# A change to a kernel

A Trainium2 kernel in raw Bass. Each change is traced through the code before it is run; then its result is given, and at the end why.

## The inputs

From the reference program:

~~~python
D_MODEL = 1024
BATCH = 1
SEQ = 512
DEPTH = 1
MLA_HEADS = 8
MLA_NOPE = 64
MLA_ROPE = 32
MLA_V = 64
MLA_Q_LORA = 512
MLA_KV_LORA = 256
DIL_HEADS = 8
DIL_HEAD_DIM = 64
DIL_PATTERNS = ((128, 1), (512, 4), (2048, 16))
DIL_WIDTH = DIL_HEADS * DIL_HEAD_DIM
MIX_WIDTH = MLA_HEADS * MLA_V + DIL_WIDTH
IN_COLS = MLA_Q_LORA + MLA_KV_LORA + MLA_ROPE + 3 * DIL_WIDTH
SPLITS = (MLA_Q_LORA,
          MLA_Q_LORA + MLA_KV_LORA,
          MLA_Q_LORA + MLA_KV_LORA + MLA_ROPE,
          MLA_Q_LORA + MLA_KV_LORA + MLA_ROPE + DIL_WIDTH,
          MLA_Q_LORA + MLA_KV_LORA + MLA_ROPE + 2 * DIL_WIDTH)
D_FF = 2816
CONV_WIDTH = 3
ROPE_THETA = 10000.0
EPS = 1e-6
Q_BLOCK = 128
NEG_INF = -1e30
DEPTH_2 = 2
MIX_WIDTH_2 = D_MODEL
DA_WIDTH = MIX_WIDTH_2 // 2
SC_WIDTH = MIX_WIDTH_2 // 4
LRU_WIDTH = MIX_WIDTH_2 - DA_WIDTH - SC_WIDTH
DA_HEAD_DIM = 64
DA_HEADS = DA_WIDTH // (2 * DA_HEAD_DIM)
NUM_BUCKETS = 32
MAX_DISTANCE = 128
SUBLN_EPS = 1e-5
SC_KERNEL = 3
def setup_inputs(seed=0):
    out = dict(first_inputs(seed))
    for name, value in second_inputs(seed + 1).items():
        if name != "x":
            out[name + "_2"] = value
    return out
def setup_inputs(seed=0):
    import zlib
    import numpy as np
    out = dict(_drawn_inputs(seed))
    spreads = {}
    factors = {'g_mix_norm': 5.883,
     'g_q_lat': 8.0,
     'g_kv_lat': 3.434,
     'g_mla_q_nope': 8.0,
     'g_mla_q_pe': 8.0,
     'g_mla_k_nope': 8.0,
     'g_mla_k_pe': 8.0,
     'g_dil_q': 8.0,
     'g_dil_k': 8.0,
     'b_conv': 4.054,
     'ffn1_norm_2': 4.244,
     'lam_k1_2': 5.199,
     'lam_k2_2': 8.0,
     'subln_gain_2': 20.081,
     'lru_conv_b_2': 113.392,
     'lru_ba_2': 200.0,
     'lru_bx_2': 200.0,
     'ffn2_norm_2': 6.284,
     'final_norm_2': 20.871,
     'lru_wa_2': 28.008,
     'lru_lambda_2': 25.312,
     'lru_conv_w_2': 8.0,
     'lru_wx_2': 8.0}
    for name, (base, spread) in spreads.items():
        noise = np.random.default_rng([zlib.crc32(name.encode()), seed]).standard_normal(out[name].shape)
        drawn = base * np.exp(spread * noise) if base else spread * noise
        out[name] = __import__('jax').numpy.asarray(drawn.astype(out[name].dtype))
    for name, factor in factors.items():
        out[name] = (out[name] * factor).astype(out[name].dtype)
    return out
~~~

## The kernel

This version passes the check below. Parts that the changes do not touch are left out, as marked.

~~~python
from contextlib import ExitStack
import math
import numpy as np
import concourse.bass as bass
from concourse import mybir
from concourse.alu_op_type import AluOpType as ALU
ACT = mybir.ActivationFunctionType
F32 = mybir.dt.float32
F32R = mybir.dt.float32r
I32 = mybir.dt.int32
P = 128
S = 512
# ... lines 13 to 68 left out
    at, n = {}, 0
# ... lines 70 to 72 left out
        at[name] = n
        n += w
    return at, n
def layer_plan():
    at, n = {}, 0
    for name, w in (("ffn1", 8), ("mix", 8), ("ffn2", 8), ("next", 8), ("subln", 1), ("sc_w", 6), ("lru_w", 8),
                    ("lru_b", 2), ("lambda", 2), ("ba", 2), ("bx", 2), ("lam", 4), ("lam_init", 1),
                    ("sub_scale", 1)):
        at[name] = n
# ... lines 82 to 95 left out
LOG_EXP = "natural_log_exp_and_others"
# ... lines 97 to 113 left out
    def at(self, *step):
        if not self.built:
            return None, 0
        kind, v = self.value[step]
        return self.sems[kind], v
# ... lines 119 to 123 left out
def build(nc, wstream, ada_in, x_in, pos_in, cols_in, layer_in, const_in, strip_in, bucket_in, rel_in, lru_in, y_out):
    scratch = nc.dram_tensor("bias_by_distance", (8, 640), F32, kind="Internal").ap()
    strips_dram = nc.dram_tensor("bias_strips", (8, P, S), F32, kind="Internal").ap()
    with ExitStack() as ctx:
        sig = Signals(nc, ctx)
        inc, land, at = sig.inc, sig.land, sig.at
        top = [-(-nc.sbuf_base // 64) * 64]
        def place(name, shape, dt=F32, where=None):
            if where is None:
                where = top[0]
                top[0] += -(-int(np.prod(shape[1:])) * 4 // 32) * 32
                assert top[0] <= nc.sbuf_usable_end, name
# ... lines 136 to 142 left out
        big = top[0]
# ... lines 144 to 192 left out
        vtok2 = region("vtok2", 34.5, [P, 4, P])
# ... lines 194 to 209 left out
        def ffn_gain(f, j):
            if f == "c":
                return col("ffn1_0", j)
            return lcol(int(f[1]), "mix" if f[0] == "1" else "next", j)
# ... lines 214 to 243 left out
        def pe_program(pe):
# ... lines 245 to 249 left out
            def unit(u, banks, inputs, parts, order=range(DT), width=P):
                pe.wait_ge(*at("lo", u))
                for kt in order:
                    if inputs:
                        pe.wait_ge(*at(*inputs(kt)))
                    for m in range(2):
                        hi, lo = parts(kt)
                        ins = mm3(bank(banks[m]), u % 2, kt * 2 + m, P, hi, lo, kt == order[0], kt == order[-1])
# ... lines 258 to 366 left out
            def turn(t):
                tile, rows, by, _, _ = source(t)
                n = TURNED.index(t)
                pe.wait_ge(*at("tile", t))
                if t == "pe":
                    pe.wait_ge(*at("turn_by"))
                    pe.wait_ge(*at("lat_lo", "q", 2))
                elif t[0] == "q":
                    pe.wait_ge(*(at("sin", before(TURNED, t, 2)) if n >= 2 else at("lat_lo", "q", 3)))
                b = 6 if t[0] == "z" else 6 + n % 2
                pe.matmul(bank(b, rows), turn_by[by][0:rows, 0:rows], tile, start=True, stop=True).then_inc(*inc("turned_t", "turned_t", t))
            def scale(t, b, *free):
                for step in free:
# ... lines 380 to 399 left out
            for n, t in enumerate(PROJECTED):
                if n + 1 < len(PROJECTED):
                    product(PROJECTED[n + 1])
                if t in TURNED:
                    turn(t)
# ... lines 405 to 417 left out
            def head_scores(h, *free):
                for step in free:
# ... lines 420 to 429 left out
                if h > 0:
                    pe.wait_ge(*at("top", h - 1))
# ... lines 432 to 435 left out
                ins.then_inc(*inc("scores", "scores", h))
            def head_values(h):
                pe.wait_ge(*(at("values_ok", h // 2) if h < 8 else at("tile", ("z", 8 + (h - 8) // 2))))
                pe.wait_ge(*(at("turned", h - 1, 1) if h else at("tile", ("v", 3))))
# ... lines 440 to 442 left out
                ins.then_inc(*inc("values", "values", h))
            def head_turn(h):
                pe.wait_ge(*at("prob", h))
                for b in range(3):
                    if b == 2:
                        pe.wait_ge(*at("turned", h, 0))
                    elif b == 1 and h % 2 == 0:
                        pe.wait_ge(*at("vtok", h))
                    else:
                        pe.wait_ge(*(at("turned", h - 1, 2 - b) if h else at("head", ("k", 6))))
# ... lines 453 to 457 left out
                    ins.then_inc(*inc("turn", "turn", h, b))
            def head_mix(h, *free):
                lo = 64 * (h % 2)
                for step in free:
# ... lines 462 to 464 left out
                for j in (0, 1, 3, 2):
                    pe.wait_ge(*at("turned", h, KAT[j][0]))
                    ins = pe.matmul(ps[lo:lo + 64, 5, P * j:S], vtok[:, j, lo:lo + 64], PT[:, KAT[j][2]:KAT[j][2] + S - P * j],
                                    start=(j == 0), stop=(j == 2))
                ins.then_inc(*inc("mix", "mix", h))
            def z_half(j, half, b, *free):
# ... lines 471 to 473 left out
                for step in free:
# ... lines 475 to 484 left out
            for h in range(8):
                z_half(h, 0, 6, ("sin", ("z", h - 1) if h else ("q", 7)))
                pe.wait_ge(*at("top", h))
# ... lines 488 to 493 left out
                turn(("z", h))
# ... lines 495 to 521 left out
            def wo_rest(c, kts, *free):
                u = N_WO + 2 + c // 4
                pe.wait_ge(*at("lo", u))
                for step in free:
# ... lines 526 to 530 left out
            for h in range(8, HEADS):
                wo_part(h - 8)
                if h < 10:
                    pe.wait_ge(*at("top", h))
# ... lines 535 to 541 left out
                if h == HEADS - 1:
                    pe.wait_ge(*at("out_lo", 13))
                    for c in range(4):
                        wo_rest(c, (0, 1, 2), ("x_part", 7) if c == 3 else ("top", h))
# ... lines 546 to 551 left out
            for c in range(4, 8):
                wo_rest(c, range(4), {4: ("turned", HEADS - 1, 2), 5: ("turned", HEADS - 1, 1), 6: ("out_lo", HEADS - 1), 7: ("head", ("z", 7))}[c])
            pe.wait_ge(*at("added", "wo", DT - 1))
            total(6, "wo")
            def feed_forward(f, a_key, before, root):
# ... lines 557 to 567 left out
                for c in range(4):
                    banks = (2 * (c % 2), 2 * (c % 2) + 1)
# ... lines 570 to 574 left out
                    for part in range(3):
# ... lines 576 to 578 left out
                        for kt in range(n):
# ... lines 580 to 582 left out
                            for m in range(2):
                                ins = mm3(bank(banks[m]), u % 2, kt * 2 + m, P, hhi[:, t, :], hlo[:, t, :], t == 0, t == FT - 1)
                        ins.then_inc(*inc("unit", "unit", u))
            feed_forward("c", "conv", [("x_wo", 0), ("x_wo", 1), ("x_wo", 2), ("x_wo", 4)], False)
            def layer(l):
# ... lines 588 to 597 left out
                def quarter(n):
                    c, m, half = 2 + n // 4, n // 2 % 2, n % 2
                    u = in2[c]
                    if n % 4 == 0:
                        pe.wait_ge(*at("lo", u))
                    if n == 0:
                        pe.wait_ge(*at("total_read", f"in2{l}"))
                    if n % 2 == 0 and n >= 4:
                        pe.wait_ge(*at("z2", l, 2 * IN2_ORDER[c - 1] + m))
                    for kt in range(4 * half, 4 * half + 4):
                        ins = mm3(bank(6 + m), u % 2, kt * 2 + m, P, ahi[:, kt, :], alo[:, kt, :], kt == 0, kt == DT - 1)
                    if n % 4 == 3:
                        ins.then_inc(*inc("unit", "unit", u))
                    elif half:
                        ins.then_inc(*inc("tile_mm", "z2_mm", l, 2 * IN2_ORDER[c] + m))
                def scores(h, m):
                    lo = 64 * m
                    if m == 0:
                        pe.wait_ge(*at("z2", l, h))
                        pe.wait_ge(*at("z2", l, 4 + h))
                    if h == 0 and m == 0:
                        pe.wait_ge(*at("z2", l, 5))
                    else:
                        pe.wait_ge(*at("top2", l, *((h, 0) if m else (h - 1, 1))))
                    for i in Q_ORDER:
                        b, off, _ = QAT[i]
                        ins = pe.matmul(ps[:, b, off:off + P * (i + 1)], z2[lo:lo + 64, h, P * i:P * (i + 1)],
                                        z2[lo:lo + 64, 4 + h, 0:P * (i + 1)], start=True, stop=True)
                    ins.then_inc(*inc("scores", "scores2", l, h, m))
                def values(h, *free):
                    pe.wait_ge(*at("z2", l, 8 + h))
                    for step in free:
                        pe.wait_ge(*at(*step))
# ... lines 631 to 643 stand in the diff
                                    src, to = QAT[i][2] + P * j, KAT[j][1] + P * (i - j)
                                    ins = pe.transpose(ps[:, (3, 4, 3)[b], to:to + P], EE[h % 2][0][:, src:src + P], C("ident"))
                        ins.then_inc(*inc("turn", "turn2", l, h, b))
                def mix(h):
                    pe.wait_ge(*at("vtok2", l, h))
                    if h > 0:
                        pe.wait_ge(*at("mixed_lo", l, h - 1))
                    for i in range(4):
                        if i < 3:
                            pe.wait_ge(*at("turned2", l, h, i))
                        for j in range(i + 1):
                            src = KAT[j][2] + P * (i - j)
                            ins = pe.matmul(ps[:, 5, P * i:P * (i + 1)], PT2[:, src:src + P], vtok2[:, j, :], start=(j == 0), stop=(j == i))
                    ins.then_inc(*inc("mix", "mix2", l, h))
                def features(h):
                    pe.wait_ge(*at("otok", l, h))
                    for i in range(4):
                        ins = pe.transpose(ps[:, 5, P * i:P * (i + 1)], otok[:, P * i:P * (i + 1)], C("ident"))
                    ins.then_inc(*inc("features", "features", l, h))
                def lru_gates(f, *free):
                    pe.wait_ge(*at("lru_x", l, f))
                    pe.wait_ge(*at("bd", LAYERS - 1))
                    for step in free:
                        pe.wait_ge(*at(*step))
                    pe.matmul(bank(3), bd[l][:, f, :], W[0][:], start=True, stop=True).then_inc(*inc("gate_mm", "gate_mm", l, f, 0))
                    pe.matmul(bank(4), bd[l][:, 2 + f, :], W[0][:], start=True, stop=True).then_inc(*inc("gate_mm", "gate_mm", l, f, 1))
                def out_part(c):
                    u = UNIT[f"wout{l}", c // 4]
                    pe.wait_ge(*at("lo", u))
                    pe.wait_ge(*(at("x_part2", l, c - 2) if c >= 2 else at("z2", l, 20 + c)))
                    for kt in range(4):
                        if c == 0:
                            pe.wait_ge(*at("mixed_lo", l, 4 + kt))
                        ins = mm3(bank(6 + c % 2), u % 2, wo_block(c, kt), P, *mixed_parts(4 + kt), kt == 0, kt == 3)
                    ins.then_inc(*(inc("unit", "unit", u) if c % 4 == 3 else inc("tile_mm", "out_part", l, c)))
                def out_rest(c):
                    u = UNIT[f"wout{l}", 2 + c // 4]
                    pe.wait_ge(*at("lo", u))
                    if c >= 4:
                        pe.wait_ge(*at(f"x_wout{l}", c - 4))
                    for kt in range(4):
                        if c == 0:
                            pe.wait_ge(*at("mixed_lo", l, kt))
                        ins = mm3(bank(c % 4), u % 2, wo_block(c, kt), P, *mixed_parts(kt), kt == 0, kt == 3)
                    if c % 2:
                        ins.then_inc(*(inc("unit", "unit", u) if c % 4 == 3 else inc("tile_mm", "out_rest", l, c)))
                quarter(0)
                scores(0, 0)
                quarter(1)
                quarter(2)
                scores(0, 1)
                quarter(3)
# ... lines 696 to 737 stand in the diff
                lru_gates(1, ("vtok2", l, 2))
                quarter(28)
# ... lines 740 to 756 stand in the diff
                    out_rest(c)
                feed_forward(f"2{l}", f"2{l}", [(f"x_wout{l}", 4 + n) for n in range(4)], True)
            for l in range(LAYERS):
                layer(l)
            pe.wait_ge(*at("added", "end", DT - 1))
            total(6, "end")
        def act_program(act):
            def split(u):
                act.wait_ge(*at("raw", AT[UNITS[u]]))
                if u >= 2:
                    act.wait_ge(*at("unit", u - 2))
                act.activation(whi[u % 2][:], raw[AT[UNITS[u]] % 2][:], ACT.Copy).then_inc(*inc("hi", "hi", u))
            def root(b, key):
                act.wait_ge(*at("total", key))
                act.activation(rstd[:], bank(b), ACT.Sqrt, bias=EPS, scale=1.0 / D).then_inc(*inc("total_read", "total_read", key))
            def residual(name, gain, sum_key, banks_done, j0=0):
                for m in range(2):
                    j = j0 + m
                    act.wait_ge(*at(name, j))
                    if gain:
                        if j == 0 and banks_done:
                            act.wait_ge(*at(*banks_done))
                        act.activation(ahi[:, j, :], x[:, j, :], ACT.Copy, scale=gain(j)).then_inc(*inc("a_hi", "a_hi", sum_key, j))
                for m in range(2):
                    j = j0 + m
                    act.wait_ge(*(at("added", sum_key, j - 2) if j >= 2 else at("clear", sum_key)))
                    act.activation(sq[m][:], x[:, j, :], ACT.Square).then_inc(*inc("x_sq", "x_sq", sum_key, j))
            def modulated(key, g, sh):
                for j in range(DT):
                    act.wait_ge(*at("scaled", key, j))
# ... lines 787 to 806 left out
            for l in range(LAYERS):
                act.dma_start(bd[l][:], lru_in[l]).then_inc(*land("d_bd", "bd", l))
# ... lines 809 to 868 left out
            def z_out(j, b):
                u = UNIT["z", 6 + j - j % 2]
                act.wait_ge(*(at("unit", u) if j % 2 else at("z_mm", j)))
                if j < 8:
                    act.activation((zq if j < 4 else zk)[:, j % 4, :], bank(b), ACT.Copy)
                    squares(("z", j), P, b)
                else:
                    act.activation(zv[:, j - 8, :], bank(b), ACT.Copy).then_inc(*inc("tile", "tile", ("z", j)))
# ... lines 877 to 896 left out
            def head_exp(h):
                act.wait_ge(*at("top", h))
# ... lines 899 to 902 left out
                ins.then_inc(*inc("exp", "exp", h))
            def head_values(h):
                act.wait_ge(*at("values", h))
                if h:
                    act.wait_ge(*at("mix", h - 1))
                act.activation(vtok[:], ps[:, 4, :].rearrange("p (j d) -> p j d", j=4), ACT.Copy).then_inc(*inc("vtok", "vtok", h))
            def head_turned(h):
                if h >= 1:
                    act.wait_ge(*at("mix", h - 1))
                for b, w, to in ((0, 512, 0), (1, 512, 512), (2, 256, 1024)):
                    act.wait_ge(*at("turn", h, b))
                    act.activation(PT[:, to:to + w], ps[:, (3, 4, 3)[b], 0:w], ACT.Copy).then_inc(*inc("turned", "turned", h, b))
            def head_out(h):
                lo = 64 * (h % 2)
                act.wait_ge(*at("mix", h))
                out = mla_out[h // 2][0][lo:lo + 64, :] if h < 8 else ahi[lo:lo + 64, h // 2, :]
                act.activation(out, ps[lo:lo + 64, 5, :], ACT.Copy).then_inc(*inc("out_hi", "out_hi", h))
            head_values(0)
            head_exp(0)
            for h in range(8):
                if h % 2 == 0:
                    split(8 + h // 2)
                z_out(h, 6)
# ... lines 926 to 928 left out
                head_out(h)
# ... lines 930 to 933 left out
            z_out(8, 6)
            z_out(9, 0)
            split(13)
            head_values(8)
            z_out(10, 6)
            head_exp(8)
            z_out(11, 6)
            split(14)
            for h in range(8, HEADS):
# ... lines 943 to 949 left out
                head_out(h)
# ... lines 951 to 997 left out
            def layer(l):
# ... lines 999 to 1002 left out
                act.preload_act_table_set(LOG_EXP)
                split(k + 3)
                def exp(h, m):
                    act.wait_ge(*at("top2", l, h, m))
                    st, e = stat[2 * (h % 2) + m], EE[h % 2][m]
                    for i in Q_ORDER:
                        w = slice(QAT[i][2], QAT[i][2] + P * (i + 1))
                        ins = act.activation(e[:, w], e[:, w], ACT.Exp, bias=st[:, 4 + i:5 + i], accum_out=st[:, 8 + i:9 + i])
                    ins.then_inc(*inc("exp", "exp2", l, h, m))
                def values(h):
                    act.wait_ge(*at("values2", l, h))
                    if h > 0:
                        act.wait_ge(*at("mix2", l, h - 1))
                    act.activation(vtok2[:], ps[:, 4, :].rearrange("p (j d) -> p j d", j=4), ACT.Copy).then_inc(*inc("vtok", "vtok2", l, h))
                def turned(h):
                    if h > 0:
                        act.wait_ge(*at("mix2", l, h - 1))
                    for b, w, to in ((0, 512, 0), (1, 512, 512), (2, 256, 1024)):
                        act.wait_ge(*at("turn2", l, h, b))
                        act.activation(PT2[:, to:to + w], ps[:, (3, 4, 3)[b], 0:w], ACT.Copy).then_inc(*inc("turned", "turned2", l, h, b))
                def sub_square(h):
                    act.wait_ge(*at("mix2", l, h))
                    if h > 0:
                        act.wait_ge(*at("sub_sq", l, h - 1))
                    for i in range(4):
                        ins = act.activation(sq[0][:, P * i:P * (i + 1)], ps[:, 5, P * i:P * (i + 1)], ACT.Square, accum_out=tiny(h, SUM)[:, i:i + 1])
                    ins.then_inc(*inc("sub_sq", "sub_sq", l, h))
                def sub_seed(h):
                    act.wait_ge(*at("sub_mean", l, h))
                    act.activation(tiny(h, LOG), tiny(h, MEAN), ACT.Ln, scale=1.0 / P).then_inc(*inc("sub_seed", "sub_log", l, h))
                    act.wait_ge(*at("sub_log", l, h))
                    act.activation(tiny(h, SEED), tiny(h, LOG), ACT.Exp, scale=-0.5).then_inc(*inc("sub_seed", "sub_seed", l, h))
                def head_out(h):
                    act.wait_ge(*at("features", l, h))
                    act.activation(mixed_parts(h)[0], bank(5), ACT.Copy, scale=lsmall[l][:, 6:7]).then_inc(*inc("mixed_hi", "mixed_hi", l, h))
# ... lines 1038 to 1040 left out
                def lru_in(f):
                    act.wait_ge(*at("z2", l, 12 + f))
                    if f > 0:
                        act.wait_ge(*at("scan", l, f - 1))
                    act.activation(W[0][:], z2[:, 12 + f, :], ACT.Identity, bias=lcol(l, "lru_b", f), scale=lcol(l, "lru_w", 6 + f))\
                        .then_inc(*inc("lru_1", "lru_1", l, f))
                def lru_gates(f):
                    nsp = lsmall[l][:, 22 + f:23 + f]
                    act.preload_act_table(ACT.Sigmoid)
                    act.wait_ge(*at("gate_mm", l, f, 0))
                    act.activation(W[1][:], bank(3), ACT.Sigmoid, bias=lcol(l, "ba", f))
                    act.wait_ge(*at("gate_mm", l, f, 1))
                    act.activation(W[2][:], bank(4), ACT.Sigmoid, bias=lcol(l, "bx", f)).then_inc(*inc("gate_x", "gate_x", l, f))
                    act.wait_ge(*at("gate_x", l, f))
                    act.activation(W[4][:], W[1][:], ACT.Tanh, scale=nsp)
                    act.preload_act_table_set(LOG_EXP)
                    act.activation(W[3][:], W[1][:], ACT.Exp, scale=nsp).then_inc(*inc("tanh", "tanh", l, f))
                def lru_sqrt(f):
                    act.preload_act_table(ACT.Sqrt)
                    act.wait_ge(*at("mult", l, f))
                    act.activation(W[4][:], W[4][:], ACT.Sqrt).then_inc(*inc("lru_sqrt", "lru_sqrt", l, f))
                    act.preload_act_table_set(LOG_EXP)
                def conv_in(f):
                    act.wait_ge(*at("conv_p", l, f))
                    if f > 0:
                        act.wait_ge(*at("mixed", l, 4))
                    act.activation(tmp[1][:], z2[:, 18 + f, :], ACT.Copy, scale=lcol(l, "sc_w", 4 + f)).then_inc(*inc("sc_1", "sc_1", l, f))
                def gelu(f):
                    act.wait_ge(*at("z2", l, 20 + f))
                    if f > 0:
                        act.wait_ge(*at("mixed", l, 6))
                    act.activation(tmp[2][:], z2[:, 20 + f, :], ACT.Gelu_apprx_tanh).then_inc(*inc("gelu", "gelu", l, f))
                exp(0, 0)
# ... lines 1074 to 1128 stand in the diff
                    residual(f"x_wout{l}", lambda j: lcol(l, "ffn2", j), f"2{l}", None, 2 * c)
                    if c in (1, 3):
                        split(k + 15 + c // 2)
                if l + 1 < LAYERS:
                    feed_forward(f"2{l}", f"1{l + 1}", lambda j: ffn_gain(f"2{l}", j), f"2{l}")
                else:
                    feed_forward(f"2{l}", "end", None, f"2{l}")
            for l in range(LAYERS):
                layer(l)
            root(6, "end")
        def dve_program(dve):
            def split(u):
                dve.wait_ge(*at("hi", u))
                s, r = u % 2, AT[UNITS[u]] % 2
                dve.tensor_tensor(wlo[s][:], raw[r][:], whi[s][:].bitcast(F32), ALU.subtract).then_inc(*inc("lo_dve", "lo", u))
            def root(key):
                dve.wait_ge(*at("total_read", key))
                dve.reciprocal(rstd[:], rstd[:]).then_inc(*inc("rstd", "rstd", key))
            def clear(key):
                dve.memset(rstd[:], 0.0).then_inc(*inc("clear", "clear", key))
            def add_square(key, j):
                dve.wait_ge(*at("x_sq", key, j))
                dve.wait_ge(*(at("added", key, j - 1) if j else at("clear", key)))
                dve.tensor_tensor(rstd[:], rstd[:], sq[j % 2][:], ALU.add).then_inc(*inc("added", "added", key, j))
            def residual(step, name, scale, gain, sum_key, j0):
                dve.wait_ge(*at(*step))
                for m in range(2):
                    dve.scalar_tensor_tensor(x[:, j0 + m, :], bank(2 * (j0 // 2 % 2) + m), scale(j0 + m), x[:, j0 + m, :], ALU.mult, ALU.add)\
                        .then_inc(*inc("x", name, j0 + m))
                if gain:
                    for m in range(2):
# ... lines 1160 to 1211 left out
            for l in range(LAYERS):
# ... lines 1213 to 1216 left out
                dve.tensor_tensor(lsmall[l][:, 6:7], lcol(l, "subln"), lcol(l, "sub_scale"), ALU.mult)
# ... lines 1218 to 1354 left out
            def head_top(h):
                dve.wait_ge(*at("scores", h))
                if h in (0, 8):
                    dve.wait_ge(*at("strip", h // 8))
                if h >= 2:
                    dve.wait_ge(*at("turn", h - 2, 2))
# ... lines 1361 to 1368 left out
                dve.tensor_scalar(st[:, 4:8], st[:, 0:4], -1.0, None, ALU.mult).then_inc(*inc("top", "top", h))
            def head_prob(h):
                st = stat[h % 2]
                dve.wait_ge(*at("exp", h))
# ... lines 1373 to 1377 left out
                ins.then_inc(*inc("prob", "prob", h))
            def head_out(h):
                lo = 64 * (h % 2)
                hi = mla_out[h // 2][0][lo:lo + 64, :] if h < 8 else ahi[lo:lo + 64, h // 2, :]
                small_part = mla_out[h // 2][1][lo:lo + 64, :] if h < 8 else alo[lo:lo + 64, h // 2, :]
                dve.wait_ge(*at("out_hi", h))
                dve.tensor_tensor(small_part, ps[lo:lo + 64, 5, :], hi.bitcast(F32), ALU.subtract).then_inc(*inc("out_lo", "out_lo", h))
# ... lines 1385 to 1387 left out
            for h in range(8):
# ... lines 1389 to 1396 left out
                head_out(h)
# ... lines 1398 to 1417 left out
            for h in range(8, HEADS):
# ... lines 1419 to 1430 left out
                head_out(h)
# ... lines 1432 to 1498 left out
            def layer(l):
                feed_forward(f"1{l}", f"in2{l}", f"1{l}")
                k = UNIT[f"in2{l}", IN2_ORDER[0]]
                def z_out(t):
                    n, m = IN2_ORDER.index(t // 2), t % 2
                    if n < 2:
                        dve.wait_ge(*at("unit", k + n))
                    else:
                        dve.wait_ge(*(at("unit", k + n) if m else at("z2_mm", l, t)))
                    dve.tensor_tensor(z2[:, t, :], bank(2 * n + m if n < 2 else 6 + m), rstd[:], ALU.mult).then_inc(*inc("z2", "z2", l, t))
                def top(h, m):
# ... lines 1510 to 1522 left out
                    dve.tensor_scalar(st[:, 4:8], st[:, 0:4], -1.0, None, ALU.mult).then_inc(*inc("top", "top2", l, h, m))
                def prob(h):
# ... lines 1525 to 1538 left out
                    ins.then_inc(*inc("prob", "prob2", l, h))
                def sub_mean(h):
                    dve.wait_ge(*at("sub_sq", l, h))
                    dve.wait_ge(*at("floor", l, h))
                    dve.tensor_tensor(tiny(h, MEAN), tiny(h, SUM), tiny(h, FLOOR), ALU.add).then_inc(*inc("sub_mean", "sub_mean", l, h))
                def sub_scale(h):
                    y = tiny(h, SEED)
                    dve.wait_ge(*at("sub_seed", l, h))
                    dve.tensor_tensor(tiny(h, SQUARE), y, y, ALU.mult).then_inc(*inc("sub_mean", "sub_y2", l, h))
                    dve.wait_ge(*at("sub_y2", l, h))
                    dve.scalar_tensor_tensor(tiny(h, SQUARE), tiny(h, MEAN), -0.5 / P, tiny(h, SQUARE), ALU.mult, ALU.mult)\
                        .then_inc(*inc("sub_mean", "sub_my2", l, h))
                    dve.wait_ge(*at("sub_my2", l, h))
                    dve.scalar_tensor_tensor(tiny(h, SCALE), tiny(h, SQUARE), 1.5, y, ALU.add, ALU.mult).then_inc(*inc("sub_mean", "sub_scale", l, h))
                    dve.wait_ge(*at("sub_scale", l, h))
                    if h > 0:
                        dve.wait_ge(*at("features", l, h - 1))
                    dve.tensor_tensor(otok[:].rearrange("p (i d) -> p i d", i=4), ps[:, 5, :].rearrange("p (i d) -> p i d", i=4),
                                      tiny(h, SCALE).unsqueeze(2).broadcast_to([P, 4, P]), ALU.mult).then_inc(*inc("otok", "otok", l, h))
                def head_out(h):
                    hi, lo = mixed_parts(h)
                    dve.wait_ge(*at("mixed_hi", l, h))
                    dve.scalar_tensor_tensor(lo, bank(5), lsmall[l][:, 6:7], hi.bitcast(F32), ALU.mult, ALU.subtract)\
                        .then_inc(*inc("mixed_lo", "mixed_lo", l, h))
# ... lines 1563 to 1566 left out
                def lru_in(f):
                    dve.wait_ge(*at("lru_1", l, f))
                    for d in range(1, 4):
                        if d > 1:
                            dve.wait_ge(*at("lru_tap", l, f, d - 1))
                        dve.scalar_tensor_tensor(W[0][:, d:], z2[:, 12 + f, 0:S - d], lcol(l, "lru_w", 2 * (3 - d) + f), W[0][:, d:],
                                                 ALU.mult, ALU.add)\
                            .then_inc(*(inc("lru_x", "lru_tap", l, f, d) if d < 3 else inc("lru_x", "lru_x", l, f)))
                def lru_mult(f):
                    r, th = W[1][:], W[4][:]
                    dve.wait_ge(*at("tanh", l, f))
                    dve.tensor_scalar(r, th, -1.0, None, ALU.add).then_inc(*inc("gate_dve", "tanh_1", l, f))
                    dve.wait_ge(*at("tanh_1", l, f))
                    dve.reciprocal(r, r).then_inc(*inc("gate_dve", "tanh_r", l, f))
                    dve.wait_ge(*at("tanh_r", l, f))
                    dve.scalar_tensor_tensor(th, th, 2.0, r, ALU.mult, ALU.mult).then_inc(*inc("gate_dve", "mult_0", l, f))
                    dve.wait_ge(*at("mult_0", l, f))
                    dve.tensor_scalar(th, th, 2.0 ** -116, None, ALU.max).then_inc(*inc("gate_dve", "mult", l, f))
                def lru_scan(f):
                    dve.wait_ge(*at("lru_sqrt", l, f))
                    dve.wait_ge(*at("lru_gx", l, f))
                    dve.tensor_tensor(W[2][:], W[2][:], W[4][:], ALU.mult).then_inc(*inc("scan", "lru_bx", l, f))
                    dve.wait_ge(*at("lru_bx", l, f))
                    dve.tensor_tensor_scan(z2[:, 12 + f, :], W[3][:], W[2][:], 0.0, ALU.mult, ALU.add).then_inc(*inc("scan", "scan", l, f))
                def conv_out(f):
                    dve.wait_ge(*at("sc_1", l, f))
                    for d in range(1, 3):
                        if d > 1:
                            dve.wait_ge(*at("sc_tap", l, f, d - 1))
                        dve.scalar_tensor_tensor(tmp[1][:, d:], z2[:, 18 + f, 0:S - d], lcol(l, "sc_w", 2 * (2 - d) + f), tmp[1][:, d:], ALU.mult, ALU.add)\
                            .then_inc(*inc("sc_tap", "sc_tap", l, f, d))
                    dve.wait_ge(*at("sc_tap", l, f, 2))
                    dve.tensor_tensor(z2[:, 14 + f, :], tmp[1][:], z2[:, 14 + f, :], ALU.mult).then_inc(*inc("mixed", "mixed", l, 4 + f))
                def gated(f):
                    dve.wait_ge(*at("gelu", l, f))
                    dve.wait_ge(*at("scan", l, f))
                    dve.tensor_tensor(z2[:, 12 + f, :], tmp[2][:], z2[:, 12 + f, :], ALU.mult).then_inc(*inc("mixed", "mixed", l, 6 + f))
                def x_part(c):
                    u = UNIT[f"wout{l}", c // 4]
                    dve.wait_ge(*(at("unit", u) if c % 4 == 3 else at("out_part", l, c)))
                    dve.tensor_tensor(x[:, c, :], bank(6 + c % 2), x[:, c, :], ALU.add).then_inc(*inc("x_part", "x_part2", l, c))
                split(k + 2)
                root(f"in2{l}")
                dve.wait_ge(*at("rstd", f"in2{l}"))
                z_out(0)
                z_out(1)
                z_out(4)
                z_out(5)
                split(k + 3)
                top(0, 0)
                z_out(8)
# ... lines 1618 to 1684 stand in the diff
                    x_part(c)
                    if c == 3:
                        split(k + 13)
                split(k + 14)
                for c in range(4):
                    residual(("unit", k + 13 + c // 2) if c % 2 else ("out_rest", l, 2 * c + 1), f"x_wout{l}", lambda j: 1.0,
                             lambda j: lcol(l, "ffn2", j), f"2{l}", 2 * c)
                    if c in (1, 3):
                        split(k + 15 + c // 2)
                feed_forward(f"2{l}", f"1{l + 1}" if l + 1 < LAYERS else "end", f"2{l}")
            for l in range(LAYERS):
                layer(l)
            root("end")
            dve.wait_ge(*at("rstd", "end"))
            for j in range(DT):
                dve.wait_ge(*at("x_sq", "end", j))
                dve.scalar_tensor_tensor(x[:, j, :], x[:, j, :], col("final", j), rstd[:], ALU.mult, ALU.mult).then_inc(*inc("y", "y", j))
        def pool_program(pool):
            pool.memset(small[:, 0:1], 1e-6)
            pool.memset(small[:, 2:3], math.pi / 2)
            pool.memset(small[:, 3:4], 1.0).then_inc(*inc("constants", "smalls"))
            pool.memset(sel[:], 0.0).then_inc(*inc("constants", "sel_clear"))
            pool.memset(own[:], 1.0).then_inc(*inc("constants", "own_clear"))
            pool.wait_ge(*at("own_clear"))
            pool.memset(sel[:, SEL_LQ:SEL_LQ + 16], 1e-6 / 512)
            pool.memset(sel[:, SEL_LKV:SEL_LKV + 8], 1e-6 / 256)
            pool.memset(sel[:, SEL_LKV + 8:SEL_LKV + 10], 1.0 / 256)
            pool.memset(sel[0:64, SEL_Q + 16:SEL_Q + 17], 1.0 / 64)
            pool.memset(sel[0:64, SEL_Z + 16:SEL_Z + 17], 1.0 / 64)
            pool.memset(sel[0:64, SEL_K + 10:SEL_K + 11], 1.0 / 64).then_inc(*inc("constants", "sel_low"))
            pool.wait_ge(*at("sel_low"))
# ... lines 1716 to 1751 left out
            pool.wait_ge(*at("top", 7))
# ... lines 1753 to 1763 left out
            def layer(l):
# ... lines 1765 to 1769 left out
                def lru_gx(f):
                    pool.wait_ge(*at("gate_x", l, f))
# ... lines 1772 to 1915 left out
def kernel(**inputs):
# ... lines 1917 to 1932 left out
    for l in range(LAYERS):
# ... lines 1934 to 1936 left out
        lam_init = 0.8 - 0.6 * math.exp(-0.3 * l)
        layers.append(columns_of(LCOL, NLCOL, {
            "ffn1": v["ffn1_norm_2"][l], "mix": v["mix_norm_2"][l], "ffn2": v["ffn2_norm_2"][l],
# ... lines 1940 to 1942 left out
            "bx": v["lru_bx_2"][l], "lam": lam, "lam_init": np.full(P, lam_init), "sub_scale": np.full(P, 1.0 - lam_init)}))
# ... lines 1944 to 1947 left out
    arrays = {
# ... lines 1949 to 1958 left out
        "lru_in": lru,
# ... lines 1960 to 1969 left out
~~~

## The check

Each version is built for the chip and then run in the instruction-level simulator with its race detector on. The run must end, and the outputs must be finite and agree with the reference within bounds. A version can fail by a data race, a semaphore race, a deadlock, NaN or inf, wrong values, a read of memory that it has not written, or a refusal by the build. The simulator fills memory that was never written with NaN and refuses most reads of bytes that still belong to an earlier tile.

## Change 1, to the kernel above

~~~diff
--- before.py
+++ after.py
@@ -631,13 +631,11 @@
                     for j in range(4):
                         ins = pe.transpose(ps[:, 4, P * j:P * (j + 1)], z2[:, 8 + h, P * j:P * (j + 1)], C("ident"))
                     ins.then_inc(*inc("values", "values2", l, h))
-                def turn(h, *free):
-                    pe.wait_ge(*at("prob2", l, h))
+                def turn(h, banks, *free):
                     for step in free:
                         pe.wait_ge(*at(*step))
-                    for b in range(3):
-                        if b == 2:
-                            pe.wait_ge(*at("turned2", l, h, 0))
+                    for b in banks:
+                        pe.wait_ge(*(at("turned2", l, h, 0) if b == 2 else at("prob2", l, h)))
                         for j in range(4):
                             if KAT[j][0] == b:
                                 for i in range(j, 4):
@@ -696,42 +694,45 @@
                 quarter(4)
                 values(0)
                 quarter(5)
+                quarter(6)
+                turn(0, (0, 1), ("vtok2", l, 0))
                 scores(1, 0)
-                quarter(6)
-                turn(0, ("vtok2", l, 0))
+                turn(0, (2,))
                 quarter(7)
                 quarter(8)
-                scores(1, 1)
                 mix(0)
                 quarter(9)
+                scores(1, 1)
                 quarter(10)
                 quarter(11)
                 features(0)
                 quarter(12)
+                values(1, ("turned2", l, 0, 1))
                 quarter(13)
-                values(1, ("turned2", l, 0, 1))
                 quarter(14)
+                turn(1, (0, 1), ("vtok2", l, 1))
                 scores(2, 0)
+                turn(1, (2,))
                 quarter(15)
-                turn(1, ("vtok2", l, 1))
                 quarter(16)
+                mix(1)
                 quarter(17)
                 scores(2, 1)
-                mix(1)
                 lru_gates(0, ("turned2", l, 1, 2))
                 quarter(18)
                 quarter(19)
+                features(1)
                 quarter(20)
-                features(1)
                 quarter(21)
                 quarter(22)
+                turn(2, (0, 1), ("gate_x", l, 0))
+                scores(3, 0)
+                turn(2, (2,))
                 quarter(23)
-                scores(3, 0)
                 quarter(24)
-                turn(2, ("gate_x", l, 0))
                 quarter(25)
+                scores(3, 1)
                 quarter(26)
-                scores(3, 1)
                 values(2, ("turned2", l, 2, 1))
                 quarter(27)
                 mix(2)
@@ -740,17 +741,18 @@
                 quarter(29)
                 features(2)
                 quarter(30)
+                values(3, ("gate_x", l, 1))
                 quarter(31)
-                values(3, ("gate_x", l, 1))
+                turn(3, (0, 1), ("vtok2", l, 3))
                 quarter(32)
-                turn(3, ("vtok2", l, 3))
+                turn(3, (2,))
                 quarter(33)
+                mix(3)
                 quarter(34)
-                mix(3)
                 quarter(35)
+                features(3)
                 out_part(0)
                 out_part(1)
-                features(3)
                 for c in range(2, DT):
                     out_part(c)
                 for c in range(DT):
@@ -1074,55 +1076,54 @@
                 exp(0, 1)
                 split(k + 4)
                 values(0)
+                turned(0)
                 exp(1, 0)
-                turned(0)
                 split(k + 5)
-                exp(1, 1)
                 sub_square(0)
                 sub_seed(0)
+                exp(1, 1)
                 split(k + 6)
                 head_out(0)
                 values(1)
                 lru_in(0)
+                turned(1)
                 exp(2, 0)
-                turned(1)
                 split(k + 7)
-                exp(2, 1)
                 sub_square(1)
                 sub_seed(1)
+                exp(2, 1)
                 lru_gates(0)
                 split(k + 8)
                 lru_sqrt(0)
                 head_out(1)
+                turned(2)
                 lru_in(1)
                 exp(3, 0)
                 split(k + 9)
-                turned(2)
                 exp(3, 1)
                 values(2)
                 sub_square(2)
-                split(k + 10)
                 sub_seed(2)
                 lru_gates(1)
+                split(k + 10)
+                lru_sqrt(1)
                 head_out(2)
-                lru_sqrt(1)
                 values(3)
+                turned(3)
+                split(k + 11)
                 conv_in(0)
-                split(k + 11)
-                turned(3)
                 conv_in(1)
+                sub_square(3)
+                sub_seed(3)
                 split_mixed(4)
                 split_mixed(5)
                 act.preload_act_table(ACT.Gelu_apprx_tanh)
                 gelu(0)
+                head_out(3)
                 gelu(1)
-                act.preload_act_table_set(LOG_EXP)
                 split_mixed(6)
-                sub_square(3)
                 split_mixed(7)
-                sub_seed(3)
                 split(k + 12)
-                head_out(3)
                 split(k + 13)
                 split(k + 14)
                 for c in range(4):
@@ -1618,67 +1619,67 @@
                 top(0, 1)
                 z_out(9)
                 split(k + 4)
+                z_out(2)
                 prob(0)
-                z_out(2)
                 top(1, 0)
                 z_out(3)
                 split(k + 5)
-                top(1, 1)
                 z_out(6)
                 sub_mean(0)
                 sub_scale(0)
+                top(1, 1)
                 z_out(7)
                 split(k + 6)
                 head_out(0)
+                z_out(12)
                 prob(1)
-                z_out(12)
+                lru_in(0)
                 top(2, 0)
-                lru_in(0)
                 z_out(13)
                 split(k + 7)
                 z_out(14)
-                top(2, 1)
                 sub_mean(1)
                 sub_scale(1)
+                top(2, 1)
+                lru_mult(0)
                 z_out(15)
-                lru_mult(0)
                 split(k + 8)
                 head_out(1)
-                prob(2)
                 lru_scan(0)
                 z_out(16)
+                prob(2)
                 lru_in(1)
+                z_out(17)
                 top(3, 0)
-                z_out(17)
                 split(k + 9)
                 z_out(10)
                 top(3, 1)
                 z_out(11)
                 sub_mean(2)
+                sub_scale(2)
                 split(k + 10)
-                sub_scale(2)
+                lru_mult(1)
+                z_out(18)
+                head_out(2)
                 prob(3)
-                head_out(2)
-                z_out(18)
-                lru_mult(1)
+                lru_scan(1)
                 z_out(19)
-                lru_scan(1)
                 split(k + 11)
                 conv_out(0)
+                conv_out(1)
                 z_out(20)
-                conv_out(1)
+                sub_mean(3)
+                sub_scale(3)
                 split_mixed(4)
                 split_mixed(5)
                 gated(0)
                 z_out(21)
-                sub_mean(3)
+                head_out(3)
                 gated(1)
                 split_mixed(6)
-                sub_scale(3)
                 split_mixed(7)
                 clear(f"2{l}")
                 split(k + 12)
-                head_out(3)
                 x_part(0)
                 x_part(1)
                 for c in range(2, DT):
~~~

### Trace

1. The hunks, in order.
- PE `turn` takes `banks`. `prob2` is waited on for b=0 and 1, `turned2(h,0)` for b=2. It touches PSUM banks 3, 4, 3, EE and kind `turn`.
- PE layer order: `scores(h,0)` goes between turn parts for h=1..3, and `mix`, `scores(h,1)`, `values`, `features` shift. Banks 3, 4, 5, the QAT banks, and 6/7 are touched.
- ACT order: `turned(h)` comes before the next head's exp. `sub_square/sub_seed` moves earlier, `head_out(3)` goes between the gelus, and one `preload_act_table_set(LOG_EXP)` is removed.
- DVE order: `prob`, `top`, `z_out`, `lru_*`, `sub_*` and `head_out(3)` are moved.
No shape, region or operand changes.

2. Does splitting `turn` lose a wait? The free wait runs at the head of the (0,1) call, and `turn(h,(2,))` has none. For b=2, bank 3 needs the ACT read of b=0 finished, which is `turned2(h,0)`. Its EE source was covered by the `prob2(h)` wait earlier on the same PE queue. The wait before b=1 repeats `prob2`. `inc("turn", ..., h, b)` is still issued b=0,1,2 from PE alone, so the counts stay monotone.

3. Banks 3 and 4 along the PE order. Values(0) fills 4, and turn 0 waits `vtok2(0)`. Mix(0) waits `turned2(0,0..2)`, which frees 3. Values(1) into 4 waits `turned2(0,1)`. Turn 1 waits `vtok2(1)`. `lru_gates(0)` waits `turned2(1,2)`, a later increment than (1,1) on ACT, so both banks are free. Turn 2 waits `gate_x(0)`, which follows both sigmoid reads. Values(2) waits `turned2(2,1)`. `lru_gates(1)` waits `vtok2(2)`, and mix(2) has waited `turned2(2,2)`. Values(3) waits `gate_x(1)`, and turn 3 waits `vtok2(3)`. Every handover has its line.

4. Bank 5. Mix(h>0) waits `mixed_lo(h-1)`, and features(h) waits `otok(h)`. `otok` comes after the DVE read, and that read follows `sub_seed`, hence ACT's `sub_sq`. In the new order mix h, features h, mix h+1 holds: mix0, features0, mix1 after quarter 16, features1 after 19, mix2 after 27, features2 after 29, mix3 after 33, features3 after 35. PSUM collisions between ACT and DVE on bank 5 are excluded by the same chain.

5. Score banks. `scores(h,m)` waits the preceding `top2`, unchanged. Scores(1,0) waits `top2(0,1)`, scores(1,1) waits `top2(1,0)`. Inserting it between turn parts touches no bank of 3/4/5 if QAT keeps its banks; that table is left out. Scores already had pending neighbours there: old scores(2,0) lay between values(1) and turn(1), and old scores(1,1) between turn(0) and mix(0).

6. Quarter arithmetic. The DVE order of tiles gives IN2_ORDER as 0,2,4,1,3,6,7,8,5,9,10. So quarters 4-7 make tiles 2,3; 8-11 make 6,7; 12-15 make 12,13; 16-19 make 14,15; 20-23 make 16,17; 24-27 make 10,11; 28-31 make 18,19; 32-35 make 20,21. Quarter 4 waits tile 8, 6 waits 9, 8 waits 2, 16 waits 12, 34 waits 19. ACT split(k+c) waits unit k+c-2.

7. Deadlock, first head. DVE passes split(k+4), whose unit k+2 is quarter 3. `z_out(2)` needs quarter 5, which is before turn 0 on PE, and then prob(0) runs. ACT values(0) releases `vtok2(0)`. PE does turn 0 b=0,1, scores(1,0) (top2(0,1) is done), then b=2 after ACT's first copy. ACT `turned(0)` ends without needing exp(1,0). DVE top(1,0) follows, and z_out(3) needs quarter 7. Z_out(6) needs quarter 9, after mix(0). Sub_scale(0) needs mix(0). Top(1,1) needs scores(1,1), right after quarter 9. This drains.

8. Deadlock, second head. Prob(1) sits behind z_out(12), which needs quarter 13, before turn 1. ACT exp(1,1), head_out(0), values(1) and lru_in(0) need top(1,1), features(0), values2(1) and tile 12, all available before turn 1. DVE z_out(12) waits only `z2_mm`. Scores(2,0) needs tiles 2 and 6 and top2(1,1). Top(2,0) then sits behind lru_in(0), whose ACT half is already done. Z_out(13) needs quarter 15, after turn 1. Good.

9. Middle and third head. `lru_mult(0)` is now before z_out(15). It needs `tanh(0)`, from ACT after exp(2,1) and the gate matmuls, and PE issues those before quarter 18. Z_out(15) needs quarter 19. Prob(2) is now behind lru_scan(0) and z_out(16), the latter needing quarter 21, before turn 2. ACT head_out(1) needs features(1), after quarter 19, before turned(2). ACT lru_in(1) has tile 13 and scan(0). Top(3,0) needs scores(3,0), between the turn 2 parts. Z_out(17) needs quarter 23. Top(3,1) after z_out(10) needs quarter 25 then scores(3,1), the PE order.

10. Suspicion: lru_scan(0) waits `lru_gx(0)` from pool, and prob(2) now follows it. If pool did floor(2), dependent on prob(2), before gx(0), the engines would lock. Pool's order, floor's wait and `conv_p` are left out. The same question concerns scan(1) ahead of z_out(19), should `conv_p(1)` precede gx(1). The printed gx wait is only `gate_x`, signalled earlier in time than either prob(2) or tile 19. No printed line shows a cycle.

11. Tail. Split(k+10) on ACT needs unit k+8 (quarter 27) and follows `lru_gates(1)`, whose matmuls come after mix(2). Features(2) needs sub_scale(2), now before split(k+10) on DVE. Prob(3) follows head_out(2), which needs features(2) after quarter 29. Values(3) needs tile 11, done. Turn 3 completes. `lo(k+10)` for quarter 32 is ready. Mix(3) needs mixed_lo(2). Z_out(20) needs quarter 33. Sub_scale(3) precedes features(3), and PE reaches that after quarter 35. ACT head_out(3) sits after gelu(0), which waits tile 20 only. DVE z_out(21) needs unit k+10, quarter 35. Gelu(1) needs tile 21 and `mixed(6)` from gated(0). Both engines then take mixed order 4,5,3,6,7, and `mixed_hi`/`mixed_lo` stay single-engine sequences. Out_part(0) waits mixed 4..7, none of which waits on out_part.

12. SBUF reuse. PT2 and vtok2 writes wait `mix2(h-1)`. Otok waits `features(h-1)`. W[0] waits `scan(f-1)`, and tmp[1] waits `mixed(4)`. Stat for h+2 is written after prob(h) on DVE: prob(0) before top(2,0), prob(1) before top(3,0). The EE guard inside `top` and region aliases are left out and unedited.

13. Table sets. Could sub_seed(3) meet the wrong set? `lru_sqrt(1)` ends with LOG_EXP, and only Copy and Square intervene before sub_seed(3), which is now ahead of the Gelu preload. Copy is filler in every set. After gelu(1) the state is Gelu. The Trainium skill's ScalarE page says the compiler back end puts a load before an activation that needs one, and `layer` reloads LOG_EXP ahead of its first `exp`. This costs time at most.

14. Weighing. No fault is certain. The riskiest new access is turn 3's or turn 2's write of banks 3/4, closed by `gate_x` and `vtok2`. The remaining doubt is the unseen pool order against lru_scan(0). The forecast is a pass.

Verdict before the run: it passes the check (chance of passing: 80 in 100).

### Result

The version passed the check.

## Why change 1 passed

A near version deadlocked:

~~~text
DeadlockException: Deadlock detected!
simulate(): machine quiescent with 47 timeline(s) still parked — deadlock:
  core 0 I-17359: parked on SemWait { wait: SyncWait { sync_type: semaphore, id: 124, ant_name: Some("s_hi"), wait_mode: sem_ge_imm, wait_value: Some(99), wait_reg: None }, receive_overhead_ns: 7 }
  core 0 I-18943: parked on SemWait { wait: SyncWait { sync_type: semaphore, id: 143, ant_name: Some("s_gate_x"), wait_mode: sem_ge_imm, wait_value: Some(2), wait_reg: None }, receive_overhead_ns: 35 }
[cut]
~~~

From that version to this one:

~~~diff
--- before.py
+++ after.py
@@ -1656,7 +1656,7 @@
                 top(3, 1)
                 z_out(11)
-                split(k + 10)
                 sub_mean(2)
                 sub_scale(2)
+                split(k + 10)
                 lru_mult(1)
                 z_out(18)
~~~

The easiest place to break is the second LRU stretch of `layer`. The change moves ACT's `split(k + 10)` behind `sub_seed(2)` and `lru_gates(1)`. `sub_seed(2)` waits for `at("sub_mean", l, h)`, and DVE's `split` waits for `at("hi", u)`. DVE must therefore issue `sub_mean(2)` before its own `split(k + 10)`. This version does: `sub_mean(2)`, `sub_scale(2)`, `split(k + 10)`.

The near version had DVE's `split(k + 10)` first. DVE then waits for a `hi` that ACT raises only after `sub_seed(2)`, and `sub_seed(2)` waits for the `sub_mean(2)` queued behind that split. The parked `s_hi` wait for 99 is likely this DVE split. The `s_gate_x` wait for 2 fits the second `gate_x` of layer 0. ACT's `lru_gates(1)` raises it behind the blocked `sub_seed(2)`. Its waiter is likely Pool's `lru_gx(1)`, which the message does not name; PE stops before `values(3, ("gate_x", l, 1))`, at `features(2)`, whose `otok` comes from the `sub_scale(2)` queued behind DVE's split.

The rule comes from the code: each engine runs its program in written order. Before the change ACT issued `split(k + 10)` ahead of `sub_seed(2)`, and DVE already had `sub_mean(2)` before its split.

On a chip. No chip run of this version is shown, and a pass in the simulator leaves that open.

The trace in hindsight. The forecast was right. Step 11 came closest to deciding it: "Features(2) needs sub_scale(2), now before split(k+10) on DVE". It has the right order, but it never pairs ACT's `sub_seed(2)` wait for `sub_mean` with DVE's wait for `hi`, which is the cycle one moved line creates. Step 14 ranked the turn writes of banks 3 and 4 as riskiest instead. The quarter and tile counts of step 6 and the bank handovers of steps 3 and 4 recount correctly. Step 5 (QAT), step 10 (Pool order) and step 12 (the guard inside `top`) rested on left-out lines. The pass settles these doubts for the simulator only.

To carry over. When a split or seed step that has halves on two in-order engines is moved on one of them, list for each half which wait the other engine's earlier items must release, and check that the two orders form no cycle.
